# A change to a kernel

A Trainium2 kernel in raw Bass. Each change is traced through the code before it is run; then its result is given, and at the end why.

## The inputs

From the reference program:

~~~python
D_MODEL = 1024
BATCH = 1
SEQ = 256
DEPTH = 1
FOURIER_GROUPS = 4
FOURIER_GROUP_DIM = 128
D_FOURIER = FOURIER_GROUPS * FOURIER_GROUP_DIM
D_CONV = D_MODEL
CONV_WIDTH = 3
N_BRANCHES = 2
D_IN_PROJ = D_FOURIER + 3 * D_CONV + N_BRANCHES * D_MODEL
N_EXPERTS = 16
EC_CAPACITY = 2
D_EXPERT = 2048
N_MOD = 6
RMS_EPS = 1e-6
PLE_DIM = 256
EPS = 1e-6
LRU_WIDTH = 1024
LRU_BLOCKS = 8
LRU_BLOCK = LRU_WIDTH // LRU_BLOCKS
LRU_CONV = 4
LRU_C = 8.0
N_HEADS = 8
HEAD_DIM = 128
N_KV_HEADS = 2
GROUP = N_HEADS // N_KV_HEADS
ATTN_WIDTH = N_HEADS * HEAD_DIM
KV_WIDTH = N_KV_HEADS * HEAD_DIM
IDX_HEADS = 8
IDX_DIM = 64
TOPK_MAX = 256
Q_BLOCK = 128
N_BUCKETS = 32
MAX_DISTANCE = 128
D_FF = 3072
FFN_CONV = 3
IN_SPLITS = (LRU_WIDTH, LRU_WIDTH, ATTN_WIDTH, KV_WIDTH, KV_WIDTH,
             IDX_HEADS * IDX_DIM, IDX_DIM, IDX_HEADS, D_MODEL, D_MODEL)
IN_WIDTH = sum(IN_SPLITS)
DEPTH_3 = 2
N_MIXERS = 3
HEAD_DIM_3 = 64
N_HEADS_3 = D_MODEL // HEAD_DIM_3
D_FF_3 = 2816
def setup_inputs(seed=0):
    out = dict(first_inputs(seed))
    for name, value in second_inputs(seed + 1).items():
        if name != "x":
            out[name + "_2"] = value
    for name, value in third_inputs(seed + 2).items():
        if name != "x":
            out[name + "_3"] = value
    return out
def setup_inputs(seed=0):
    import zlib
    import numpy as np
    out = dict(_drawn_inputs(seed))
    spreads = {}
    factors = {'g_norm_mix': 3.415,
     'b_gate': 7.129,
     'g_norm_moe': 4.852,
     'b_router': 8.0,
     'lru_conv_b_2': 3.728,
     'lru_ba_2': 8.0,
     'lru_bx_2': 8.0,
     'q_norm_2': 7.429,
     'k_norm_2': 7.9,
     'ffn_conv_b_2': 8.0,
     'ple_norm_2': 6.779,
     'ffn1_norm_3': 8.0,
     'mix_norm_3': 8.0,
     'ffn2_norm_3': 8.0,
     'nsa_ck_pe_3': 8.0,
     'swa_sinks_3': 166.33,
     'final_norm_3': 186.408,
     'nsa_cv_pe_3': 8.0}
    for name, (base, spread) in spreads.items():
        noise = np.random.default_rng([zlib.crc32(name.encode()), seed]).standard_normal(out[name].shape)
        drawn = base * np.exp(spread * noise) if base else spread * noise
        out[name] = jnp.asarray(drawn.astype(out[name].dtype))
    for name, factor in factors.items():
        out[name] = (out[name] * factor).astype(out[name].dtype)
    return out
~~~

## The kernel

This version passes the check below. Parts that the changes do not touch are left out, as marked.

~~~python
from contextlib import ExitStack
import numpy as np
import concourse.bass as bass
from concourse import mybir
T, D = 256, 1024
P = 128
TT, DC = T // P, D // P
EPS = 1e-6
NEG = -1e30
NE, CAP, DE = 16, 32, 2048
F2, F3 = 3072, 2816
NSLOT, SLAB = 3, 4096
NCELL = 16
NB, BL, BS = 15, 32, 16
# ... lines 15 to 58 left out
    at, where, cols = 0, {}, []
# ... lines 60 to 66 left out
    def col(a):
        a = a.reshape(-1, P)
        return a.T
# ... lines 70 to 77 left out
    b_ada = v("b_ada").reshape(-1)
    parts = {"g_final": v("g_final"), "gate_m": b_ada[2 * D:3 * D],
             "gate_f": b_ada[5 * D:6 * D], "b_router": v("b_router"), "sinks": v("swa_sinks_3")}
    at, where, rows = 0, {}, []
# ... lines 82 to 87 left out
class Plan:
# ... lines 89 to 91 left out
        self.batch0, self.work0, self.slab0, self.kinds, self.times = {}, {}, {}, {}, {}
# ... lines 93 to 95 left out
    def add(self, name, kinds, frees=(), times=1, split=0):
        self.split0[name], self.split_body[name] = self.splits, split
        self.splits += split * times
        for k in range(times):
            self.split_end += [self.batches + k * len(kinds) + f + 1 for f in frees[:split]]
        self.batch0[name], self.work0[name], self.slab0[name] = self.batches, self.works, self.slabs
        self.kinds[name], self.times[name] = kinds, times
        self.slab0_body[name] = len(frees)
        for k in range(times):
            self.slab_end += [self.batches + k * len(kinds) + f + 1 for f in frees]
        self.batches += times * len(kinds)
        self.works += times * kinds.count("W")
        self.slabs += times * len(frees)
    def done(self, name, i):
        return self.batch0[name] + i + 1
    def work(self, name, i):
        return self.work0[name] + self.kinds[name][:i].count("W")
def nsa_at(m, part, i=0):
# ... lines 114 to 119 left out
def pv2_at(m, part, d=0):
# ... lines 121 to 123 left out
def swa_at(m, part, i=0):
# ... lines 125 to 132 left out
SCORE_AT = [("score", 0), ("score", 1)] + [("gate_b", i) for i in (0, 1, 3, 4, 5, 6)]
# ... lines 134 to 154 stand in the diff
    p.add("router_bias", "W")
    p.add("norm1b0", "A")
    p.add("w_o1b", "A")
# ... lines 158 to 171 stand in the diff
    p.add("experts_last", one + cells + cells + "W" + "WW" + cells + "AA")
    p.add("norm2", "WWWW")
    p.add("lru_x", "WW", [1])
    p.add("lru_x1", "WW", [1], split=1)
# ... lines 176 to 230 left out
def network(nc, dram, out, const_at, col_at, row_at):
# ... lines 232 to 235 left out
    plan = make_plan()
    ctx = ExitStack()
    def sb(name, shape):
        return ctx.enter_context(nc.sbuf_tensor(name, shape, fp32))
    twins = {}
    def twinned(name, shape):
        with nc.sbuf_tensor(name, shape, fp32) as plain:
            pass
        twins[name] = ctx.enter_context(nc.sbuf_tensor(f"{name}_r", shape, fp32r))
        return plain
    def sem(name):
        return ctx.enter_context(nc.semaphore(name))
# ... lines 248 to 250 left out
    ring = [twinned(f"ring{i}", [P, SLAB]) for i in range(NSLOT)]
# ... lines 252 to 256 left out
    HT = twinned("HT", [P, 4096])
    hT = HT[:, 2048:4096].rearrange("p (c t) -> p c t", t=T)
    AB, AC = twinned("AB", [P, 4096]), twinned("AC", [P, 4096])
    A = [twinned(f"A{i}", [P, 2048]) for i in range(9) if i not in (1, 2, 7)]
# ... lines 261 to 265 left out
    g_w_high = twins["AC"][:, 3584:3968].rearrange("p (k n) -> p k n", n=48)
    g_w_low = twins["w_nsa_gate"]
# ... lines 268 to 271 left out
    ones = sb("ones", [P, P])
# ... lines 273 to 282 left out
    c_pad = tmp[2][:, 0:256].rearrange("p (k m) -> p k m", m=32)
    def const(name, shape=None, **k):
        at, n = const_at[name]
        v = consts[:, at:at + n]
        return v.rearrange(shape, **k) if shape else v
    def col(name, i=0, n=1):
        return cols[:, col_at[name][0] + i:col_at[name][0] + i + n]
    def row(name):
        at, n = row_at[name]
        return rows[:, at:at + n]
# ... lines 293 to 297 left out
    ident = const("ident")
    fm = lambda a: a[:, :].rearrange("p (c t) -> p c t", t=T)
    junk = hT[:, :, :].rearrange("p (a c) t -> p a (c t)", a=TT)
    masks_in = A[6][:, 0:2 * TT * T]
    ss, ms, rstd = narrow(2), narrow(2), narrow(2)
    ss4, rstd_half = narrow(4), narrow(2)
# ... lines 304 to 310 stand in the diff
    uf = A[0][:, 0:1024].rearrange("p (t n) -> p t n", t=TT)
# ... lines 312 to 328 left out
    e_act, e_h, e_hT, e_y = (A[3][:, 512:1024], A[3][:, 1024:1536], A[3][:, 1536:2048], A[4][:, 0:512])
# ... lines 330 to 359 left out
    h_high, h_low = h_both[:, 0, :, :], h_both[:, 1, :, :]
    u_high, u_low = fm(twins["AB"][:, 0:2048]), fm(twins["AC"][:, 0:2048])
    h2_high, h2_low = fm(twins["AB"][:, 0:2048]), fm(twins["AB"][:, 2048:4096])
# ... lines 363 to 375 left out
    def split_areas(name, s):
# ... lines 377 to 387 left out
        if name == "w_out2":
            a, b = (("A4", "A8"), ("A5", "A6"))[s]
# ... lines 390 to 396 stand in the diff
        if name in ("nsa_out", "swa_out"):
# ... lines 398 to 409 left out
    xn_flat = xn[:, :, :].rearrange("p t d -> p (t d)")
# ... lines 411 to 419 stand in the diff
    hid = A[0][:, 0:1536].rearrange("p (f t) -> p f t", t=T)
# ... lines 421 to 458 left out
    bank_pair = [ctx.enter_context(nc.psum_tensor(f"bank_pair{i}", [P, 1024], fp32)) for i in range(2)]
    bank = [pair[:, at:at + 512] for pair in bank_pair for at in (0, 512)]
    bank += [ctx.enter_context(nc.psum_tensor(f"bank{i}", [P, 512], fp32)) for i in range(4, 8)]
    acc = [[bank[0], bank[1]], [bank[2], bank[3]]]
    products_done = sem("products_done")
    bank_copied = [sem(f"bank_copied{i}") for i in range(4)]
    slab_loaded = [sem(f"slab_loaded{i}") for i in range(NSLOT)]
    cell_loaded = [sem(f"cell_loaded{i}") for i in range(NCELL)]
# ... lines 467 to 469 left out
    ident_loaded = sem("ident_loaded")
# ... lines 471 to 473 left out
    def filled(eng, name, i, it=0):
        eng.wait_ge(products_done, plan.done(name, i) + it * len(plan.kinds[name]))
    def loaded(eng, name, s, it=0):
        n = plan.slab0[name] + s
        per_pass = plan.slab0_body[name] // NSLOT * 32 if plan.times[name] > 1 else 0
        eng.wait_ge(slab_loaded[n % NSLOT], 32 * (n // NSLOT + 1) + it * per_pass)
        return ring[n % NSLOT]
    def split_number(name, s, it=0):
        return plan.split0[name] + s + 1 + it * plan.split_body[name]
    def work_bank(name, i):
        return bank[4 + plan.work(name, i) % 4]
    def copied(eng, name, i, it=0):
        w = plan.work(name, i)
        eng.wait_ge(bank_copied[w % 4], w // 4 + 1 + it * (plan.kinds[name].count("W") // 4))
    def frees(ins, name, i):
        return ins.then_inc(bank_copied[plan.work(name, i) % 4], 1)
# ... lines 490 to 501 left out
    names = ("c_act_ready", "c_pad_ready", "mod_ready", "x_new", "squares_done", "mean_ready", "rstd_ready",
             "xn_ready", "conv_ready", "z_ready", "logit_ready", "exp_ready", "prob_ready", "mask_ready",
             "zeroed", "sel_ready", "sel_prob_ready", "xe_ready", "w_scaled", "slots_ready", "e_y_ready", "rows_out", "bias_in",
             "lam_exp_in", "lam_exp_out", "sp_ready", "ua_ready", "tanh_done", "decay_done", "mult_in",
             "mult_out", "scan_done", "lru_ready", "qk_ready", "relu_used", "att_in", "att_exp",
# ... lines 507 to 513 stand in the diff
    N_INPUTS, N_FILLS = 16 * 9, 6
# ... lines 515 to 529 left out
    def cell_ready(eng, i, pair):
        eng.wait_ge(cell_loaded[i % NCELL], 48 * pair + 16 * (i // NCELL + 1))
# ... lines 532 to 535 left out
    def _(sp):
        def k_rows(w, c0, n):
            return w[:, c0:c0 + n].rearrange("(k p) n -> p k n", p=P)
        def two_halves(slot, src, n):
            dst = ring[slot][:, 0:8 * n].rearrange("p (k n) -> p k n", k=8)
            return [(dst[:, 4 * a:4 * a + 4, :], src[:, 4 * a:4 * a + 4, :]) for a in range(2)]
# ... lines 542 to 556 left out
        def load(name, s, halves, it=0, after=None):
            n = plan.slab0[name] + s
            if 0 <= n - plan.slab0["lru_x"] < NSLOT:
                after = plan.done("experts_last", E_SIZE + L_DOWN)
            if n >= NSLOT:
                sp.wait_ge(products_done, (plan.slab_end[n - NSLOT] if after is None else after))
            for dst, src in halves:
                sp.dma_start(dst, src).then_inc(slab_loaded[n % NSLOT], 16)
        def slot(name, s):
            return (plan.slab0[name] + s) % NSLOT
# ... lines 567 to 569 left out
        def loop(name, slab):
            body = plan.slab0_body[name]
            for s in range(body):
                load(name, s, slab(s, 0))
            with sp.Fori(1, plan.times[name]) as it:
# ... lines 575 to 592 stand in the diff
            j, e = i % 24, 2 * pair + i // 24
            if j < 16:
                w = w_gate_e if j < 8 else w_up_e
# ... lines 596 to 603 stand in the diff
                return plan.batch0["experts"] + cell_batch(E_CELLS, i - NCELL) + pair * 2 * E_SIZE
            return plan.batch0["experts"] + cell_batch(E_CELLS, i + 32) + (pair - 1) * 2 * E_SIZE
        for s in (4, 5):
            for half in range(2):
                copied(sp, f"in{s}", half)
        expert_cell(0, 0)
        load("conv_out", 1, two_halves(slot("conv_out", 1), k_rows(dram("w_conv_out"), 512, 512), 512))
        dense("w_o0", dram("w_o"), 1)
# ... lines 612 to 629 stand in the diff
            expert_cell(i, 0)
        with sp.Fori(1, NE // 2 - 1) as pair:
            for i in range(48):
                sp.wait_ge(products_done, cell_used(i, pair))
                expert_cell(i, pair)
        last0 = plan.batch0["experts_last"]
        for i in range(48):
            sp.wait_ge(products_done, cell_used(i, NE // 2 - 1) if i < NCELL
# ... lines 638 to 655 left out
        def ffn_slab(name, w_up, w_down, width, f0):
            def slab(s, it):
                if s < 2:
                    return gate_up(slot(name, s), w_up, it * 512 + f0 + s * 256, width)
                return row_block_at(slot(name, s), w_down, it * 512 + f0, 4)
# ... lines 661 to 702 left out
    def _(pe):
        mm = nc.tensor.matmul
        def open_bank(name, i, it=0):
            w = plan.work(name, i)
            if w >= 4:
                pe.wait_ge(bank_copied[w % 4], w // 4 + it * (plan.kinds[name].count("W") // 4))
            return bank[4 + w % 4]
        def slab(name, s, it=0):
            return loaded(pe, name, s, it)
        def split_slab(name, s, it=0):
            number = split_number(name, s, it)
            pe.wait_ge(S["low_ready"], 2 * number - 1)
            low = twins[f"ring{(plan.slab0[name] + s) % NSLOT}"]
            areas, second, whole = split_areas(name, s), halves(name, s)[1][0], []
            def at(c, n):
                if c >= second and not whole:
                    whole.append(pe.wait_ge(S["low_ready"], 2 * number))
                start, area = [a for a in areas if a[0] <= c][-1]
                return area[:, c - start:c - start + n], low[:, c:c + n]
            return at
        def mm3(out_, lhs, rhs, start, stop):
            mm(out_, lhs[0], rhs[0], start=start, stop=False, skip_group_check=True)
            mm(out_, lhs[0], rhs[1], start=False, stop=False, skip_group_check=True)
            return mm(out_, lhs[1], rhs[0], start=False, stop=stop, skip_group_check=True)
        def h_parts(k, at=0, n=T):
            return h_high[:, k, at:at + n], h_low[:, k, at:at + n]
        def batch(ins):
            ins.then_inc(products_done, 1)
# ... lines 731 to 755 left out
        def fresh(k):
            def parts(c, at=0, n=T):
                if c % 2:
                    copied(pe, NORMS[k], c // 2)
                else:
                    pe.wait_ge(S["low_norm"], 4 * split_norm(k) + c // 2 + 1)
                return h_parts(c, at, n)
            return parts
        def rstd_row(k):
            pe.wait_ge(S["r_diag"], R_NORMS.index(k) + 1)
            mm(bank[0][:, 0:T], ones[:, :], diag[:, :, :].rearrange("p t j -> p (t j)"), start=True, stop=True)\
                .then_inc(S["r_summed"], 1)
        def feature_major(name, b0, s, src, n_k, n_f=4, stride=512, c0=0, ready=None, behind=None,
                          batches=None):
# ... lines 770 to 784 left out
        def feature_major3(name, b0, s, parts, n_k=DC, n_f=4, stride=512, src=None, between=None, inside=None):
            w = split_slab(name, s)
            for g in range(n_f // 2):
                if between and g:
                    between()
                b = open_bank(name, b0 + g if between is None or g == 0 else Q_AT[name][b0 + g])
                for f in range(2):
                    for k in range(n_k):
                        rhs = parts(k) if g + f == 0 or src is None else src(k)
                        last = mm3(b[:, f * T:(f + 1) * T], w(k * stride + (2 * g + f) * P, P), rhs,
                                   k == 0, k == n_k - 1)
                    if inside and g and f == 0:
                        inside()
                batch(last)
# ... lines 799 to 805 left out
        def to_acc3(name, s, high, low, h=None, ts=range(TT), ready=None):
            w = split_slab(name, s)
            for t in ts:
                tile = slice(t * P, (t + 1) * P)
                for k in range(DC):
                    if ready and t == ts[0]:
                        ready(k)
                    last = mm3(acc[t][s if h is None else h][:, :], (high[:, k, tile], low[:, k, tile]), w(512 * k, 512),
                               k == 0, k == DC - 1)
# ... lines 815 to 851 stand in the diff
        for g in range(4):
            b = open_bank("dft_a", g)
            for t in range(TT):
                last = mm(b[:, :], uf[:, t, g * P:(g + 1) * P], dft_seq[:, t, :], start=(t == 0), stop=(t == 1))
            batch(last)
        all_copied("dft_a", range(4))
        for i in range(2):
            b = open_bank("dft_b", i)
            for j in range(2):
                mm(b[:, j * T:(j + 1) * T], const("dft_cos"), dft_v[:, 2 * i + j, 0:T], start=True, stop=False)
# ... lines 862 to 877 stand in the diff
        to_acc3("w_o0", 0, z_high, z_low, 0, ready=z_ready)
        to_acc3("w_o1", 0, z_high, z_low, 1, (0,))
# ... lines 880 to 907 left out
        pe.wait_ge(S["xT_first"], 2)
# ... lines 909 to 915 left out
        for t in range(TT):
            for h in range(2):
                mm(acc[t][h][:, :], zeros[:, 0:P], zeros[:, :], start=True, stop=False, skip_group_check=True)
        pe.wait_ge(S["prob_ready"], 1)
        b = open_bank("probsT", 0)
# ... lines 921 to 928 stand in the diff
        b = open_bank("maskT", 0)
        for t in range(TT):
            last = nc.tensor.transpose(b[:, t * NE:(t + 1) * NE], mask[:, t * P:(t + 1) * P], ident[0:NE, 0:NE])
        batch(last)
        copied(pe, "maskT", 0)
        b = open_bank("slots", 0)
# ... lines 935 to 941 stand in the diff
                b = open_bank(name, i + half, it)
# ... lines 943 to 947 left out
        def expert(name, pos, pair, it, i_hT, i_down, last_one):
            at, e = E_SIZE * pos, 2 * pair + pos
            for part in range(2):
# ... lines 951 to 953 left out
                for k in range(DC):
                    w = cell_ready(pe, 24 * pos + 8 * part + k, pair)
                    for j in range(4):
                        last = mm(b[32 * j:32 * j + 32, :], xe_now[:, k, :], w[:, 512 * j:512 * j + 512],
                                  start=(k == 0), stop=(k == DC - 1), tile_position=(0, 32 * j),
                                  skip_group_check=True)
# ... lines 960 to 968 left out
            else:
                for t in range(TT):
                    for h in range(2):
                        mm(acc[t][h][:, :], ident, x[:, t, 512 * h:512 * h + 512], start=False, stop=False,
                           skip_group_check=True)
# ... lines 974 to 982 stand in the diff
            b = open_bank(name, at + i_down, it)
            for m in range(4):
                for hh in range(2):
                    w = cell_ready(pe, 24 * pos + 16 + 2 * m + hh, pair)
                    for qq in range(2):
                        q = 2 * hh + qq
                        for half in range(2):
                            j = 32 * (2 * half + qq)
                            last = mm(b[j:j + 32, :], e_hT[:, q * P + 32 * m:q * P + 32 * m + 32],
                                      w[:, qq * D + 512 * half:qq * D + 512 * half + 512],
                                      start=(m == 0 and hh == 0), stop=(m == 3 and hh == 1),
                                      tile_position=(0, j), skip_group_check=True)
# ... lines 995 to 997 left out
            for half in range(2):
                for t in range(TT):
                    last = mm(acc[t][half][:, :], scat_now[64 * half:64 * half + 64, t * P:(t + 1) * P],
                              e_y[64 * half:64 * half + 64, :], start=False, stop=last_one,
                              tile_position=(64 * half, 0), skip_group_check=True)
# ... lines 1003 to 1009 stand in the diff
        expert("experts_last", 0, NE // 2 - 1, 0, E_HT, E_DOWN, False)
        expert("experts_last", 1, NE // 2 - 1, 0, L_HT, L_DOWN, True)
        raw_normT(2, "norm2")
        def h_ready(k):
            if k % 2:
                copied(pe, "norm2", k // 2)
            else:
                pe.wait_ge(S["h_even"], k // 2 + 1)
        def h2_parts(k, at=0, n=T):
            return h2_high[:, k, at:at + n], h2_low[:, k, at:at + n]
        def h2_fresh(k):
            if k % 2 == 0:
                pe.wait_ge(S["h2_split"], k // 2 + 1)
# ... lines 1023 to 1066 left out
        def indexer(i):
            t, m = i // 4, i % 4
            if i >= 2:
                pe.wait_ge(S["relu_done"], i - 1)
# ... lines 1071 to 1414 left out
    def _(act):
        run = nc.scalar.activation
        def copy_out(name, i, dst, n=512, scale=1.0, rows_=P, it=0):
            filled(act, name, i, it)
            frees(run(dst, work_bank(name, i)[0:rows_, 0:n], ACT.Copy, scale=scale), name, i)
# ... lines 1420 to 1428 left out
        def raw_norm(k, name, gain):
            part_squares(k, 0)
            for g in range(4):
                filled(act, name, g)
                for c in range(2):
                    i = 2 * g + c
                    ins = run(h_high[:, i, :], work_bank(name, g)[:, c * T:(c + 1) * T], ACT.Identity,
                              scale=gain[:, i:i + 1])
                ins.then_inc(S["high_norm"], 1)
            part_squares(k, 1)
        def copy_rstd_row(k):
            n = R_NORMS.index(k)
            act.wait_ge(S["r_summed"], n + 1)
            run(r_row[:, :], bank[0][:, 0:T], ACT.Copy).then_inc(S["r_row_ready"], 1)
        def high(name, s, it=0):
            j = split_number(name, s) - 1
            if plan.times[name] == 1 and j >= 2 and not name.startswith("ffn") \
                    and name not in ("attn_out", "w_out2"):
                act.wait_ge(products_done, plan.split_end[j - 2])
            w = loaded(act, name, s, it)
            for at, area in halves(name, s):
                run(area[:, :], w[:, at:at + area.shape[1]], ACT.Copy).then_inc(S["high_ready"], 1)
# ... lines 1451 to 1454 left out
            frees(ins, name, i)
# ... lines 1456 to 1478 stand in the diff
        for g in range(4):
            copy_out("dft_a", g, dft_v[:, g, :])
        for i in range(2):
            filled(act, "dft_b", i)
            run(y_high[:, 2 * i:2 * i + 2, :].rearrange("p g t -> p (g t)"), work_bank("dft_b", i)[:, :],
                ACT.Copy).then_inc(S["y_high"], 1)
        for s in range(10):
# ... lines 1486 to 1491 left out
            for half in range(2):
                if s < 4:
                    at = 4 * (s % 2) + 2 * half
                    dst = (f_v, f_b)[s // 2][:, at:at + 2, :]
                    copy_out(f"in{s}", half, dst.rearrange("p g t -> p (g t)"))
                if s >= 6:
                    i = 2 * (s - 6) + half
# ... lines 1499 to 1508 stand in the diff
        part_squares(1, 0)
        for g in range(2):
            copy_out("norm1a", g, xT[:, 2 * g:2 * g + 2, :].rearrange("p c t -> p (c t)"))
        for t in range(TT):
# ... lines 1513 to 1515 left out
            if t == 0:
                filled(act, "norm1b0", 0)
                for g in range(2):
                    run(xT[:, 4 + 2 * g:6 + 2 * g, 0:P],
                        work_bank("norm1b", g)[:, :].rearrange("p (c t) -> p c t", c=2)[:, :, 0:P], ACT.Copy)\
# ... lines 1521 to 1528 stand in the diff
            filled(act, name, at + 7, it)
            frees(run(e_act, work_bank(name, at + 7)[:, :], ACT.Silu), name, at + 7)
            copy_out(name, at + E_SCAT, scat_now, n=T, it=it)
# ... lines 1532 to 1540 left out
        for h in range(2):
            for t in range(TT):
                p = TT * h + t
                act.wait_ge(S["x_new"], x_parts(2, p + 1))
                part = slice(512 * h, 512 * h + 512)
# ... lines 1546 to 1550 left out
        for i in range(4):
            two_ = slice(2 * i, 2 * i + 2)
            act.wait_ge(S["h_scaled"], i + 1)
            run(h2_high[:, two_, :], hT[:, two_, :], ACT.Copy).then_inc(S["h2_high"], 1)
# ... lines 1555 to 1692 left out
        def ffn3(n, k, before=None, i=0):
# ... lines 1694 to 1755 left out
        for m in range(8):
# ... lines 1757 to 1768 left out
            run(o_high[:, m, :], work_bank("nsa_heads", nsa_at(m, "out"))[:, 0:T], ACT.Copy).then_inc(S["o_high"], 1)
# ... lines 1770 to 1779 left out
        for t in range(TT):
            ins = run(v4[:, t, :], work_bank("swa_kv", 0)[:, T + t * P:T + (t + 1) * P], ACT.Identity,
                      scale=rstd[:, t:t + 1])
# ... lines 1783 to 1789 left out
        def swa_high(m):
            filled(act, "swa_heads", swa_at(m, "out"))
            run(o_high[:, m, :], work_bank("swa_heads", swa_at(m, "out"))[:, 0:T], ACT.Copy).then_inc(S["o_high"], 1)
        for i in range(4):
            if i == 3:
                swa_exps(0)
            copy_out("swa_q", Q_AT["swa_q"][i], q3[:, 2 * i:2 * i + 2, :].rearrange("p g t -> p (g t)"),
                     scale=64 ** -0.5)
# ... lines 1798 to 1813 left out
    def _(pool):
        pool.dma_start(cols[:, :], dram("cols")).then_inc(cols_loaded, 16)
        fills = [(c_pad[:, :, :], 0.0), (ones[:, :], 1.0), (ones_mean[:, :], 1.0 / P), (zeros[:, :], 0.0),
                 (neg_half[:, :], -0.5), (eps_col[:, :], EPS)]
# ... lines 1818 to 1824 stand in the diff
        def rsqrt(k):
# ... lines 1826 to 1831 left out
        pool.dma_start(consts[:, P:n_const], dram("consts")[:, P:n_const]).then_inc(tables_loaded, 16)
# ... lines 1833 to 1840 left out
        for dst, src in loads:
# ... lines 1842 to 1852 left out
        src = bass.AP(tensor=skew.tensor, offset=T - 1 - P, ap=[[8 * 512 - 1, P], [512, 8], [1, T]])
# ... lines 1854 to 1859 left out
        pool.dma_start(row("gate_m"), wide(dram("final_norm"), 0, P)).then_inc(S["final_row_in"], 16)
# ... lines 1861 to 1863 left out
    def _(dve):
# ... lines 1865 to 1879 left out
        def low(name, s, it=0, which=(0, 1)):
            slot = (plan.slab0[name] + s) % NSLOT
            for half in which:
                at, area = halves(name, s)[half]
                dve.wait_ge(S["high_ready"], 2 * split_number(name, s, it) - 1 + half)
                part = slice(at, at + area.shape[1])
                v.tensor_tensor(twins[f"ring{slot}"][:, part], ring[slot][:, part], area[:, :].bitcast(fp32),
                                      ALU.subtract).then_inc(S["low_ready"], 1)
        def low_norm(k, name, gain):
            for i in range(DC):
# ... lines 1890 to 1896 left out
                else:
                    ins.then_inc(S["low_norm"], 1)
        def rstd_diag(k):
# ... lines 1900 to 1903 left out
            ins.then_inc(S["r_diag"], 1)
        def rstd_row_in(k):
            dve.wait_ge(S["r_row_ready"], R_NORMS.index(k) + 1)
# ... lines 1907 to 1922 left out
        dve.wait_ge(S["c_act_ready"], 1)
# ... lines 1924 to 1953 stand in the diff
            frees(v.tensor_tensor(y_low[:, two, :].rearrange("p g t -> p (g t)"), work_bank("dft_b", i)[:, :],
                                  y_high[:, two, :].rearrange("p g t -> p (g t)").bitcast(fp32), ALU.subtract),
                  "dft_b", i)
        for s in range(8):
# ... lines 1958 to 1983 left out
            if s == 7:
                for c in range(DC):
                    ins = v.scalar_tensor_tensor(f_bc[:, c, 0:T - 1], f_cv[:, c, 1:T], col("w_conv", 2 * DC + c),
# ... lines 1987 to 2001 stand in the diff
        for i in range(4):
            filled(dve, "fourier_out", i)
            two = slice(2 * i, 2 * i + 2)
            frees(v.tensor_tensor(f_z[:, two, :].rearrange("p c t -> p (c t)"), work_bank("fourier_out", i)[:, :],
# ... lines 2006 to 2008 left out
        for i in range(4):
            filled(dve, "conv_out", i)
            if i >= 2:
                dve.wait_ge(S["z_ready"], i - 1)
            two = slice(2 * i, 2 * i + 2)
            frees(v.tensor_tensor(tmp[i % 2][:, :], work_bank("conv_out", i)[:, :],
                                  f_gb[:, two, :].rearrange("p c t -> p (c t)"), ALU.mult), "conv_out", i)
# ... lines 2016 to 2021 left out
            v.tensor_tensor(z_low[:, two, :].rearrange("p c t -> p (c t)"), z, zh.bitcast(fp32), ALU.subtract)\
                .then_inc(S["z_ready"], 1)
            if i == 0:
# ... lines 2025 to 2032 stand in the diff
            v.tensor_tensor(dst, w_router[:, :, :], wide(by.rearrange("p (k a) -> p k a", a=1), 2, NE), ALU.mult)\
                .then_inc(S["w_scaled"], 1)
        def add_gated(t, h, gate):
            part = slice(512 * h, 512 * h + 512)
# ... lines 2037 to 2072 left out
        src = probT
# ... lines 2074 to 2120 left out
        def expert(name, pos, pair, it):
# ... lines 2122 to 2124 left out
            product(name, pos, it)
# ... lines 2126 to 2136 stand in the diff
        link(ins)
        lam = col("lru_lambda_2", 0, 8)
# ... lines 2139 to 2167 left out
        for k in range(DC):
# ... lines 2169 to 2173 left out
            else:
                ins.then_inc(S["h_even"], 1)
# ... lines 2176 to 2183 left out
        ins.then_inc(S["r_diag"], 1)
# ... lines 2185 to 2188 left out
        for i in range(4):
            two = slice(2 * i, 2 * i + 2)
            v.tensor_tensor(hT[:, two, :], h_raw[:, two, :], r_two, ALU.mult).then_inc(S["h_scaled"], 1)
        for i in range(4):
            two = slice(2 * i, 2 * i + 2)
            dve.wait_ge(S["h2_high"], i + 1)
            v.tensor_tensor(h2_low[:, two, :], hT[:, two, :], h2_high[:, two, :].bitcast(fp32), ALU.subtract)\
                .then_inc(S["h2_split"], 1)
        low("lru_x1", 0)
        for t in range(TT):
            v.tensor_scalar(x[:, t, :], x[:, t, :], rstd4[:, t:t + 1], None, ALU.mult).then_inc(S["x_scaled"], 1)
# ... lines 2200 to 2497 left out
        for half in range(2):
# ... lines 2499 to 2506 left out
        for i, (src, pe_) in enumerate(((kp, "nsa_ck_pe_3"), (vp, "nsa_cv_pe_3"))):
# ... lines 2508 to 2592 left out
        for half in range(2):
# ... lines 2594 to 2630 left out
            v.scalar_tensor_tensor(xn[:, t, :], x[:, t, :], rstd[:, t:t + 1], row("gate_m"), ALU.mult, ALU.mult)\
# ... lines 2632 to 2662 left out
~~~

## The check

Each version is built for the chip and then run in the instruction-level simulator with its race detector on. The run must end, and the outputs must be finite and agree with the reference within bounds. A version can fail by a data race, a semaphore race, a deadlock, NaN or inf, wrong values, a read of memory that it has not written, or a refusal by the build. The simulator fills memory that was never written with NaN and refuses most reads of bytes that still belong to an earlier tile.

## Change 1, to the kernel above

~~~diff
--- before.py
+++ after.py
@@ -134,21 +134,22 @@
 GATE_B_AT = (2, 7, 8, 9)
 def make_plan():
     p = Plan()
-    for m in range(4):
-        p.add(f"mod{m}a", "W", [0])
-        p.add(f"mod{m}b", "W")
-        if m == 1:
+    for s in range(4):
+        p.add(f"mod0_{s}", "A" if s else "W", [0])
+        if s == 2:
             p.add("norm0", "AAAA")
-    p.add("uf", "WW", [1], split=1)
+    p.add("mod0", "W")
+    p.add("uf", "WW", [1])
     p.add("dft_a", "WWWW")
     p.add("dft_b", "WW")
     for s in range(10):
         p.add(f"in{s}", "WW", [1], split=1)
-        p.add(*((f"mod{4 + s // 2}a", "W", [0]) if s % 2 == 0 else (f"mod{4 + s // 2}b", "W")))
+        if s < 8:
+            p.add(f"mod{1 + s // 4}_{s % 4}", "A", [0])
+        if s in (4, 8):
+            p.add(f"mod{s // 4}", "WWW")
     p.add("fourier_out", "WWWW", [3], split=1)
-    p.add("mod9a", "W", [0])
     p.add("conv_out", "WWWW", [1, 3], split=2)
-    p.add("mod9b", "W")
     p.add("w_o0", "A", [0], split=1)
     p.add("w_o1", "A", [5], split=1)
     p.add("norm1a", "WW")
@@ -158,14 +159,10 @@
     p.add("norm1b", "WW")
     p.add("router", "WW")
     p.add("probsT", "W")
-    p.add("mod10a", "W", [0])
-    p.add("mod11a", "W", [0])
     p.add("bias_row", "W")
     p.add("maskT", "W")
     p.add("slots", "W")
-    p.add("mod10b", "W")
     p.add("gather0", "WW")
-    p.add("mod11b", "W")
     cells = "A" * 7 + "W"
     one = cells + cells + "W" + "WW" + "WW" + cells + "A"
     p.add("experts", one + one, times=NE // 2 - 1)
@@ -304,7 +301,7 @@
     sg4, ms4, rstd4 = narrow(4), narrow(4), narrow(4)
     c_act = narrow(8)
     mod_part = tmp[3]
-    mod_part_late = A[4][:, 1088:1600]
+    pick_rows = ident.rearrange("p (j m) -> p j m", m=32)[:, :, 0]
     gate_rows = A[4][:, 1088:1600]
     modc = narrow(48)
     g_mix, g_moe = narrow(8), narrow(8)
@@ -390,7 +387,7 @@
             return [(0, t_[a]), (2048, t_[b])]
         if name == "swa_kv":
             return [(0, t_["AB"][:, 0:2048])]
-        if name in ("uf", "fourier_out", "conv_out", "w_o0", "w_o1") or name.startswith("in"):
+        if name in ("fourier_out", "conv_out", "w_o0", "w_o1") or name.startswith("in"):
             if (plan.split0[name] + s) % 2 == 0:
                 return [(0, t_["AB"])]
             return [(0, twins["xn"][:, :, :].rearrange("p t d -> p (t d)")), (2048, t_["A8"])]
@@ -411,9 +408,10 @@
     root = [xn_flat[:, 512 * i:512 * i + 512] for i in range(4)] + [tmp[2]]
     w_o_areas = [[AB[:, 0:2048], AB[:, 2048:4096]] if len(split_areas(f"w_o{h}", 0)) == 1 else [xn_flat, A[8][:, :]]
                  for h in range(2)]
-    ring_cells = [ring[plan.slab0[name] % NSLOT][:, at:at + 2048]
-                  for name in ("w_o1", "mod10a", "mod11a") for at in (0, 2048)]
-    cell = [A[2], A[0], A[5], A[1], A[6]] + w_o_areas[0] + w_o_areas[1] + [A[7]] + ring_cells
+    ring_cells = [[ring[(plan.slab0[name] + s) % NSLOT][:, at:at + 2048] for at in (0, 2048)]
+                  for name, s in (("conv_out", 1), ("w_o0", 0), ("w_o1", 0))]
+    cell = [A[2], A[0], A[5]] + ring_cells[0] + [A[1], A[6]] + w_o_areas[0] + ring_cells[1] + w_o_areas[1] \
+        + [A[7]] + ring_cells[2]
     assert len(cell) == NCELL
     def hidden_tiles(n):
         return (F2 + n * F3) // P
@@ -507,7 +505,7 @@
              "att_ready", "merged_ready", "merged_whole", "lru_whole", "o2_high", "conv_in", "gelu_done", "rope_ready", "final_row_in", "high_ready",
              "low_ready", "high_norm", "h0_split", "y_high", "o_high", "hid_whole", "hid_split", "cmp_x_ready", "cmp_in",
              "cmp_exp", "cmp_ready", "max3_ready", "exp3_done", "masks16_ready", "p3_ready", "out_ready",
-             "out_stored", "low_norm", "x_scaled", "h_even", "relu_done", "h0_copied", "h_scaled", "h2_high", "h2_split", "xT_first", "r_diag", "r_summed", "r_row_ready", "rope_table", "ple_gated", "g_w_high", "g_w_low")
+             "out_stored", "low_norm", "x_scaled", "h_even", "relu_done", "h0_copied", "h_scaled", "h2_high", "h2_split", "xT_first", "r_diag", "r_summed", "r_row_ready", "rope_table", "ple_gated", "g_w_high", "g_w_low", "mod_copied", "h0_high")
     S = {n: sem(n) for n in names}
     NORMS = ["norm0", "norm1", "g_final", "norm2", "norm3", "norm4", "ffnorm0", "nsa_norm", "ffnorm1",
              "ffnorm2", "swa_norm", "ffnorm3", "final"]
@@ -575,18 +573,20 @@
                 for s in range(body):
                     n = plan.slab0[name] + body + s
                     load(name, s, slab(s, it), after=plan.slab_end[n - NSLOT] + (it - 1) * len(plan.kinds[name]))
-        def modulation(m):
-            load(f"mod{m}a", 0, two_halves(slot(f"mod{m}a", 0), k_rows(dram("w_ada"), 512 * m, 512), 512))
-        for m in range(4):
-            modulation(m)
+        def modulation(g, s):
+            name, w = f"mod{g}_{s}", dram("w_ada")
+            dst = ring[slot(name, 0)][:, :].rearrange("p (k n) -> p k n", k=2)
+            load(name, 0, [(dst[:, a, :], w[(2 * s + a) * P:(2 * s + a + 1) * P, 2048 * g:2048 * g + 2048])
+                           for a in range(2)])
+        for s in range(4):
+            modulation(0, s)
         w_in = dram("w_in")
         dense("uf", w_in, 1)
         for s in range(10):
             dense(f"in{s}", w_in, 1, 512 + 512 * s)
-            if s % 2 == 0:
-                modulation(4 + s // 2)
+            if s < 8:
+                modulation(1 + s // 4, s % 4)
         load("fourier_out", 0, row_block(slot("fourier_out", 0), dram("w_fourier"), 0, 4))
-        modulation(9)
         load("conv_out", 0, two_halves(slot("conv_out", 0), k_rows(dram("w_conv_out"), 0, 512), 512))
         w_gate_e, w_up_e, w_down_e = dram("w_gate_e"), dram("w_up_e"), dram("w_down_e")
         def expert_cell(i, pair):
@@ -596,8 +596,8 @@
                 src = w[bass.ds(e * D + (j % 8) * P, P), :]
                 dst = cell[i % NCELL][:, :]
             else:
-                src = w_down_e[bass.ds(e * DE + (j - 16) * 256, 256), :].rearrange("(k p) n -> p k n", p=P)
-                dst = cell[i % NCELL][:, :].rearrange("p (k n) -> p k n", k=2)
+                src = w_down_e[bass.ds(e * DE + (j - 16) * 256, 256), :].rearrange("(p k) n -> p (k n)", p=P)
+                dst = cell[i % NCELL][:, :]
             sp.dma_start(dst, src).then_inc(cell_loaded[i % NCELL], 16)
         def cell_used(i, pair):
             if i >= NCELL:
@@ -612,18 +612,13 @@
         dense("w_o1", dram("w_o"), 1, 512)
         for i in range(4):
             copied(sp, "fourier_out", i)
-        for i in (1, 2):
-            expert_cell(i, 0)
-        modulation(10)
-        sp.wait_ge(S["z_ready"], 4)
-        for i in (3, 4):
-            expert_cell(i, 0)
-        modulation(11)
-        for i in range(5, NCELL):
-            if i in (5, 7):
-                sp.wait_ge(products_done, plan.done("w_o0" if i == 5 else "w_o1b", 0))
-            if i in (12, 14):
-                sp.wait_ge(products_done, plan.done(f"mod{10 + (i - 12) // 2}a", 0))
+        for i in range(1, NCELL):
+            if i == 3:
+                sp.wait_ge(products_done, plan.done("conv_out", 3))
+            if i == 5:
+                sp.wait_ge(S["z_ready"], 4)
+            if i in (7, 11):
+                sp.wait_ge(products_done, plan.done("w_o0" if i == 7 else "w_o1b", 0))
             expert_cell(i, 0)
         for i in range(NCELL, 48):
             sp.wait_ge(products_done, cell_used(i, 0))
@@ -815,37 +810,44 @@
             batch(last)
         pe.wait_ge(fills_done, N_FILLS)
         pe.wait_ge(S["c_pad_ready"], 1)
-        def modulation(m):
-            w = slab(f"mod{m}a", 0)
-            b = open_bank(f"mod{m}a", 0)
-            for k in range(DC):
-                j = 32 * (k % 4)
-                last = mm(b[j:j + 32, :], c_pad[:, k, :], w[:, 512 * k:512 * k + 512], start=(k < 4),
-                          stop=(k >= 4), tile_position=(0, j), skip_group_check=True)
+        mod_bank = [open_bank("mod0_0", 0), bank[0], bank[1]]
+        def modulation(g, s):
+            w = slab(f"mod{g}_{s}", 0)
+            for a in range(2):
+                k = 2 * s + a
+                for j in range(4):
+                    at = 2048 * a + 512 * j
+                    last = mm(mod_bank[g][32 * j:32 * j + 32, :], c_pad[:, k, :], w[:, at:at + 512], start=(k == 0),
+                              stop=(k == DC - 1), tile_position=(0, 32 * j), skip_group_check=True)
             batch(last)
-        def modulation_sum(m):
-            copied(pe, f"mod{m}a", 0)
-            b = open_bank(f"mod{m}b", 0)
-            if m // 2 in (2, 5):
-                part = mod_part_late if m == 11 else mod_part
-                last = mm(b[:, :], ones[:, :], part[:, :], start=True, stop=True)
+        def modulation_sum(g):
+            if g:
+                pe.wait_ge(S["mod_copied"], g)
             else:
-                for c in range(4):
-                    last = mm(b[:, c:c + 1], mod_part[:, c * P:(c + 1) * P], ones[:, 0:1],
-                              start=True, stop=True)
+                copied(pe, "mod0_0", 0)
+            b = open_bank(f"mod{g}", 0)
+            for c in range(4):
+                last = mm(b[:, 4 * c:4 * c + 4], mod_part[:, c * P:(c + 1) * P], pick_rows, start=True, stop=True)
             batch(last)
-        for m in range(4):
-            modulation(m)
-            modulation_sum(m)
-            if m == 1:
+            for h in range(2 if g else 0):
+                j = 32 * (h if g == 1 else 2 + h)
+                b = open_bank(f"mod{g}", 1 + h)
+                batch(mm(b[:, :], ones[j:j + 32, :], mod_part[j:j + 32, :], start=True, stop=True,
+                         tile_position=(j, 0), skip_group_check=True))
+        for s in range(4):
+            modulation(0, s)
+            if s == 2:
                 first_normT()
-        w = split_slab("uf", 0)
+        pe.wait_ge(ident_loaded, 16)
+        modulation_sum(0)
+        w = slab("uf", 0)
         for t in range(TT):
             b = open_bank("uf", t)
             for k in range(DC):
                 if t == 0 and k % 2 == 0:
-                    pe.wait_ge(S["h0_split"], k // 2 + 1)
-                last = mm3(b[:, :], h_parts(k, t * P, P), w(512 * k, 512), k == 0, k == DC - 1)
+                    pe.wait_ge(S["h0_copied"], k // 2 + 1)
+                last = mm(b[:, :], hT[:, k, t * P:(t + 1) * P], w[:, 512 * k:512 * k + 512], start=(k == 0),
+                          stop=(k == DC - 1))
             batch(last)
         all_copied("uf", range(2))
         pe.wait_ge(tables_loaded, 16)
@@ -862,16 +864,21 @@
                 last = mm(b[:, j * T:(j + 1) * T], const("dft_sin"), dft_v[:, 2 * i + j, T:2 * T],
                           start=False, stop=True)
             batch(last)
+        def h0_fresh(k):
+            if k % 2 == 0:
+                pe.wait_ge(S["h0_split"], k // 2 + 1)
+            return h_parts(k)
         for s in range(10):
-            feature_major3(f"in{s}", 0, 0, h_parts)
-            (modulation if s % 2 == 0 else modulation_sum)(4 + s // 2)
+            feature_major3(f"in{s}", 0, 0, h_parts if s else h0_fresh, src=h_parts)
+            if s < 8:
+                modulation(1 + s // 4, s % 4)
+            if s in (4, 8):
+                modulation_sum(s // 4)
         all_copied("dft_b", range(2))
         feature_major3("fourier_out", 0, 0, lambda k: (y_high[:, k, :], y_low[:, k, :]), 4, n_f=8, stride=D)
-        modulation(9)
         pe.wait_ge(S["conv_ready"], 1)
         for s in range(2):
             feature_major3("conv_out", 2 * s, s, lambda k: (bc_high[:, k, :], bc_low[:, k, :]))
-        modulation_sum(9)
         def z_ready(k):
             if k % 2 == 0:
                 pe.wait_ge(S["z_ready"], k // 2 + 1)
@@ -921,8 +928,6 @@
         for t in range(TT):
             last = nc.tensor.transpose(b[0:NE, t * P:(t + 1) * P], prob[:, t, :], ident)
         batch(last)
-        modulation(10)
-        modulation(11)
         b = open_bank("bias_row", 0)
         batch(mm(b[0:8, :], rel_in[:, :], const("buckets")[0:32, :], start=True, stop=True))
         pe.wait_ge(S["mask_ready"], 1)
@@ -935,7 +940,6 @@
         mm(b[:, 0:NE], const("tri"), maskT[:, 0, :], start=True, stop=True)
         mm(b[:, NE:2 * NE], ones[:, :], maskT[:, 0, :], start=True, stop=False)
         batch(mm(b[:, NE:2 * NE], const("tri"), maskT[:, 1, :], start=False, stop=True))
-        modulation_sum(10)
         def gather(name, i, n, it):
             pe.wait_ge(S["sel_ready"], n)
             for half in range(2):
@@ -974,9 +978,9 @@
             copied(pe, name, at + E_UP, it)
             for half in range(2):
                 b = open_bank(name, at + i_hT + half, it)
+                pair_rows = e_h[:, 2 * half * P:(2 * half + 2) * P].rearrange("p (f q) -> p q f", q=2)
                 for q in range(2):
-                    last = nc.tensor.transpose(b[:, q * P:(q + 1) * P],
-                                               e_h[:, (2 * half + q) * P:(2 * half + q + 1) * P], ident)
+                    last = nc.tensor.transpose(b[:, q * P:(q + 1) * P], pair_rows[:, q, :], ident)
                 batch(last)
             for half in range(2):
                 copied(pe, name, at + i_hT + half, it)
@@ -1003,7 +1007,6 @@
                 if last_one or half:
                     batch(last)
         gather("gather0", 0, 1, 0)
-        modulation_sum(11)
         with pe.Fori(0, NE // 2 - 1) as pair:
             for pos in range(2):
                 expert("experts", pos, pair, pair, E_HT, E_DOWN, False)
@@ -1456,23 +1459,24 @@
         act.wait_ge(cols_loaded, 16)
         act.wait_ge(fills_done, N_FILLS)
         run(c_act, col("c", 0, 8), ACT.Silu).then_inc(S["c_act_ready"], 1)
-        def modulation(m):
-            copy_out(f"mod{m}a", 0, (mod_part_late if m == 11 else mod_part)[:, :])
-        modulation(0)
         act.wait_ge(x_loaded, 16)
         squares(0)
-        for m in range(1, 4):
-            modulation(m)
-        high("uf", 0)
+        filled(act, "mod0_3", 0)
+        frees(run(mod_part[:, :], work_bank("mod0_0", 0)[:, :], ACT.Copy), "mod0_0", 0)
+        def modulation(g):
+            filled(act, f"mod{g}_3", 0)
+            run(mod_part[:, :], bank[g - 1][:, :], ACT.Copy).then_inc(S["mod_copied"], 1)
         act.wait_ge(S["mod_ready"], 1)
         for g in range(4):
             filled(act, "norm0", g)
             for c in range(2):
                 k = 2 * g + c
-                for dst in (hT[:, k, :], h_high[:, k, :]):
-                    ins = run(dst, bank[g][:, c * T:(c + 1) * T], ACT.Identity,
-                              scale=g_mix[:, k:k + 1], bias=modc[:, k:k + 1])
+                ins = run(hT[:, k, :], bank[g][:, c * T:(c + 1) * T], ACT.Identity,
+                          scale=g_mix[:, k:k + 1], bias=modc[:, k:k + 1])
             ins.then_inc(S["h0_copied"], 1)
+        for g in range(4):
+            act.wait_ge(S["h0_copied"], g + 1)
+            run(h_high[:, 2 * g:2 * g + 2, :], hT[:, 2 * g:2 * g + 2, :], ACT.Copy).then_inc(S["h0_high"], 1)
         high("in0", 0)
         for t in range(TT):
             copy_out("uf", t, uf[:, t, :])
@@ -1499,10 +1503,9 @@
                     dst = (f_ga, f_gb)[i // 4]
                     two(f"in{s}", half, lambda f, b: run(dst[:, 2 * (i % 4) + f, :], b, ACT.Sigmoid,
                                                          bias=col("b_gate", 2 * i + f)))
-            if s % 2 == 0:
-                modulation(4 + s // 2)
+            if s in (3, 7):
+                modulation(1 + s // 4)
         high("conv_out", 0)
-        modulation(9)
         high("conv_out", 1)
         high("w_o0", 0)
         high("w_o1", 0)
@@ -1521,8 +1524,6 @@
                         .then_inc(S["xT_first"], 1)
         act.wait_ge(S["logit_ready"], 1)
         run(logit[:, :, :], logit[:, :, :], ACT.Exp).then_inc(S["exp_ready"], 1)
-        modulation(10)
-        modulation(11)
         copy_out("bias_row", 0, bias_row, rows_=8)
         def expert(name, pos, it, i_hT, i_down):
             at = E_SIZE * pos
@@ -1818,7 +1819,7 @@
         assert len(fills) == N_FILLS
         for dst, v in fills:
             nc.gpsimd.memset(dst, v).then_inc(fills_done, 1)
-        loaded(pool, "mod0a", 0)
+        loaded(pool, "mod0_0", 0)
         pool.dma_start(x[:, :, :], dram("x").rearrange("(t p) d -> p t d", p=P)).then_inc(x_loaded, 16)
         pool.dma_start(consts[:, 0:P], dram("consts")[:, 0:P]).then_inc(ident_loaded, 16)
         pool.wait_ge(fills_done, N_FILLS)
@@ -1924,30 +1925,30 @@
         v.tensor_copy(c_pad[:, :, 0:1], c_act[:, :].rearrange("p (k a) -> p k a", a=1)).then_inc(S["c_pad_ready"], 1)
         dve.wait_ge(ident_loaded, 16)
         normalise(0)
-        def modulation(m):
-            name, i = f"mod{m}b", 0
-            filled(dve, name, i)
-            b = work_bank(name, i)
-            if m // 2 in (2, 5):
-                dst = row("gate_m" if m < 6 else "gate_f")[:, (m % 2) * 512:(m % 2) * 512 + 512]
-                frees(v.tensor_tensor(dst, b[:, :], dst, ALU.add), name, i)
-            else:
-                frees(v.tensor_tensor(modc[:, 4 * m:4 * m + 4], b[:, 0:4], col("b_ada", 4 * m, 4), ALU.add), name, i)
-        def modulated_gain(dst, ms_, scale_at, g):
-            for m in ms_:
-                copied(dve, f"mod{m}b", 0)
+        def modulation(g, j0, n):
+            name, at = f"mod{g}", 16 * g + 4 * j0
+            filled(dve, name, 0)
+            by_chunk = work_bank(name, 0)[:, 0:16].rearrange("p (c j) -> p j c", j=4)[:, j0:j0 + n, :]
+            frees(v.tensor_tensor(modc[:, at:at + 4 * n].rearrange("p (j c) -> p j c", c=4), by_chunk,
+                                  col("b_ada", at, 4 * n).rearrange("p (j c) -> p j c", c=4), ALU.add), name, 0)
+            for h in range(2 if g else 0):
+                filled(dve, name, 1 + h)
+                dst = row("gate_m" if g == 1 else "gate_f")[:, 512 * h:512 * h + 512]
+                frees(v.tensor_tensor(dst, work_bank(name, 1 + h)[:, :], dst, ALU.add), name, 1 + h)
+        def modulated_gain(dst, groups, scale_at, g):
+            for m in groups:
+                copied(dve, f"mod{m}", 0)
             v.scalar_tensor_tensor(dst, modc[:, scale_at:scale_at + 8], 1.0, col(g, 0, 8), ALU.add, ALU.mult)\
                 .then_inc(S["mod_ready"], 1)
-        for m in range(4):
-            modulation(m)
-        modulated_gain(g_mix, range(4), 8, "g_norm_mix")
-        low("uf", 0)
+        modulation(0, 0, 4)
+        modulated_gain(g_mix, (0,), 8, "g_norm_mix")
+        low("in0", 0)
+        filled(dve, "uf", 1)
         for g in range(4):
-            dve.wait_ge(S["h0_copied"], g + 1)
+            dve.wait_ge(S["h0_high"], g + 1)
             two = slice(2 * g, 2 * g + 2)
             v.tensor_tensor(h_low[:, two, :], hT[:, two, :], h_high[:, two, :].bitcast(fp32), ALU.subtract)\
                 .then_inc(S["h0_split"], 1)
-        low("in0", 0)
         for i in range(2):
             dve.wait_ge(S["y_high"], i + 1)
             two = slice(2 * i, 2 * i + 2)
@@ -1987,15 +1988,19 @@
                                                  f_bc[:, c, 0:T - 1], ALU.mult, ALU.add)
                 link(ins)
                 link(v.tensor_tensor(f_bc[:, :, :], f_bc[:, :, :], f_b[:, :, :], ALU.mult))
-            if s % 2:
-                modulation(4 + s // 2)
+            if s == 4:
+                modulation(1, 2, 2)
         low("in9", 0)
         link(v.tensor_copy(bc_high[:, :, :], f_bc[:, :, :]))
         v.tensor_tensor(bc_low[:, :, :], f_bc[:, :, :], bc_high[:, :, :].bitcast(fp32), ALU.subtract)\
             .then_inc(S["conv_ready"], 1)
         low("fourier_out", 0)
         dve.wait_ge(S["conv_ready"], 1)
-        modulation(8)
+        modulation(2, 0, 2)
+        modulated_gain(g_moe, (1, 2), 32, "g_norm_moe")
+        for g in (1, 2):
+            for h in range(2):
+                copied(dve, f"mod{g}", 1 + h)
         for s in range(6, 10):
             for half in range(2):
                 copied(dve, f"in{s}", half)
@@ -2025,8 +2030,6 @@
                 low("conv_out", 1)
             if i == 1:
                 low("w_o0", 0)
-        modulation(9)
-        modulated_gain(g_moe, range(4, 10), 32, "g_norm_moe")
         low("w_o1", 0)
         dve.wait_ge(S["mod_ready"], 2)
         for dst, by in ((w_scaled, g_moe), (w_shifted, modc[:, 24:32])):
@@ -2126,11 +2129,7 @@
             stage(name, E_SIZE * pos + E_GATHER, it)
             scaled_out(name, E_SIZE * pos + E_DOWN, it)
         select(0)
-        modulation(10)
         stage("gather0", 0, 0)
-        modulation(11)
-        for m in (10, 11):
-            copied(dve, f"mod{m}b", 0)
         for half in range(2):
             part = slice(64 * half, 64 * half + 64)
             ins = v.tensor_copy(gate_rows[part, :], row("gate_f")[part, 512 * half:512 * half + 512])
~~~

### Trace

**1. Hunks in order.**
- Plan: `mod0_0..3`, `mod0`, `mod1_*`, `mod2_*` replace twelve a/b pairs. `uf` loses its split. `mod10*` and `mod11*` go.
- Names: `pick_rows` is a strided view of `ident`; `mod_part_late` goes.
- `split_areas`: `uf` is dropped, so the AB versus xn/A8 parity shifts.
- `cell`: the order of 16 cells and their ring slots changes.
- Semaphores: `mod_copied` and `h0_high` are added.
- SP: `w_ada` comes as [128, 2048] row blocks, `w_down_e` rows are paired, and the cell waits change.
- PE: modulation accumulates in work bank 4, `bank[0]` and `bank[1]`; `uf` is plain fp32; `h0_fresh` is added; expert transposes use step 2.
- ACT: `mod_part` copies, then `hT` first and `h_high` from it.
- Pool: waits on `mod0_0`.
- DVE: new `modulation`, a wait on `uf`, and earlier gains.

**2. Do plan batches match PE order?** The plan gives mod0_0, mod0_1, mod0_2, norm0 (4), mod0_3, mod0, uf (2). PE calls `first_normT()` at `s == 2`, then `modulation(0, 3)`, `modulation_sum(0)` and uf. At s=4 both sides give in4, mod2_0, mod1 (three batches, one plus two gate rows). At s=8 both give in8, mod2 (three). They agree.

**3. Work numbers.** mod0_0 is 0, mod0 is 1, uf 2-3, dft_a 4-7, dft_b 8-9, in0..in4 10-19, mod1 20-22, in5..in8 23-30, mod2 31-33, in9 34-35, fourier_out 36-39, conv_out 40-43. norm1a starts at 44; before it started at 56. Both are 0 mod 4, and the four W entries removed afterwards keep that residue. Work 0 is freed once, by ACT after `filled(act, "mod0_3", 0)`.

**4. Modulation values.** `c_pad[:, k, :]` has 32 columns with only column 0 nonzero, so `mod_part[32j, n]` is column 2048g + 512j + n and the other rows are zero. `pick_rows` holds identity columns 0, 32, 64 and 96, so output column 4c+j is that value at n = 128c+p. DVE reads `"p (c j) -> p j c"` into `modc[16g+4j+c]`. Group 1 with j0=2 fills 24..31, and group 2 with j0=0 fills 32..39, as `w_shifted` and `modulated_gain(..., 32, ...)` need. gate_m (2048..3071) is group 1, j=0,1; gate_f (5120..6143) is group 2, j=2,3, matching `2 + h`. The indices are right.

**5. Is the accumulation legal?** `start=(k == 0)` is issued once for each column tile 32j. The Trainium skill (PSUM) says the start clears a bank × quadrant, so the four groups are independent, and different column tiles may share a bank. The K=32 gate matmuls at row tiles 0/32 and 64/96 write separate work banks. Row tile 96 is among the starts that the Trainium skill's TensorE page allows.

**6. Does `bank[0]` collide with norm0?** PE writes it first after in0. in0 needs `h0_split` 4, which needs `h0_high` 4, which ACT issues after its own waits on `h0_copied`, behind the norm0 reads. ACT reads `bank[0]` after mod1_3 and `bank[1]` after mod2_3. The next writer of `bank[0]` is w_o0 and of `bank[1]` w_o1, both after `pe.wait_ge(S["mod_copied"], g)` with g=2. While ACT reads `bank[0]`, PE's modulation adds only to `bank[1]`. `mod_part` is overwritten after `filled` on mod1_3 and mod2_3, each later than the preceding sum. Ordered.

**7. hT and its halves.** PE's uf waits for `h0_copied` k//2+1 before chunk k. ACT reads `hT` for `h_high` after waiting for its own increment. Could `h_low` share bytes with `hT`? Even if so, DVE writes only after `filled(dve, "uf", 1)` and `h0_high`, so both readers are finished. in0's first pass waits through `h0_fresh`; the later passes follow it.

**8. Can in0 or uf deadlock?** DVE's `low("in0", 0)` needs ACT's high, which follows the h0_high copies and needs only `mod_ready` and norm0 before them. uf opens works 2 and 3 without a wait. in0's slab 5 waits for mod0_2. All progress.

**9. Middle trip, s=4.** ACT waits for mod1_3 after in3; PE issues it right after in3. PE's sum then opens works 20-22, needing 16, 17 and 18. Work 18 is in4 half 0, whose release lies in omitted lines. ACT's printed branches copy s<4 and s>=6, so in4 falls to DVE, whose `modulation(1, 2, 2)` closes that trip's body. in5 half 1 is work 24 and needs work 20, freed there. No printed cycle.

**10. Last trip.** in9 half 1 is work 35 and needs mod2's work 31. DVE frees that only after `low("fourier_out", 0)`. Does ACT copy in9 before making fourier_out's high part? That would be a cycle. No such call is printed after the ACT loop, where `high("conv_out", 0)` follows directly, so it sits in the omitted lines above `for half`. It waits for `split_end[8]`, in8, and for slab 23, which waits for mod2_3. Neither depends on in9. DVE waits for in9's copies only after `modulation(2, 0, 2)`. Closed on that placement.

**11. Split parity.** in0 is now 0 (AB), in1 is 1 (xn/A8), fourier_out 10, conv_out 11 and 12, w_o0 13 (xn/A8), w_o1 14 (AB). `high` waits for `split_end[j - 2]`, the last user of the same area. `w_o_areas` tests `len(...) == 1`, so it follows the swap. in1's write to xn follows norm0's transposes. AB now holds in0 weights during the DFT; where `dft_v` lies is left out, so its separation from AB cannot be shown from printed lines.

**12. Slabs and cells.** mod0 is 0-3, uf 4, in0/mod1_0 5/6 through in7/mod2_3 19/20, in8 21, in9 22, fourier_out 23, conv_out 24-25, w_o0 26, w_o1 27, lru_x 28. Slots for conv_out 1, w_o0 and w_o1 are 1, 2, 0: distinct. Cells 3,4 wait for conv_out 3. Cells 5,6 wait for `z_ready` 4. Cells 7-10 (xn, A8, slot 2) wait for w_o0. Cells 11-15 (AB, A7, slot 0) wait for w_o1b, the last use of both the AB high part and slot 0. The list counts 3+2+2+2+2+2+1+2 = 16. lru_x keeps slab number 28.

**13. Expert permutation.** The down cell now puts row (2m+hh)·256 + 2p+qq on partition p at block qq. The transpose takes `e_h` column 256·half + 2f+q into block q. With half=hh and q=qq these agree, so only the summing order changes. The source k and n dims are contiguous, so `(k n)` merges.

**14. Removed work.** The late modulations go with their ACT, DVE and SP counterparts. gate_f is complete before `gate_rows` reads it, by `copied(dve, f"mod{g}", 1 + h)`. `mod_ready` still reaches 2 before its wait. DVE's gate adds have one PSUM input each.

**15. Weighing.** No fault follows from printed lines. The riskiest new access is the in-place-capable `h_low` write beside the plain uf matmuls, closed by `filled(dve, "uf", 1)`. What remains open is the hidden home of `dft_v` relative to AB and the hidden in4 release. The forecast is a pass.

Verdict before the run: it passes the check (chance of passing: 80 in 100).

### Result

The version passed the check. It also gave the right result on a Trainium2 chip.

## Why change 1 passed

A near version deadlocked:

~~~text
DeadlockException: Deadlock detected!
simulate(): machine quiescent with 54 timeline(s) still parked — deadlock:
  core 0 I-11123: parked on SemWait { wait: SyncWait { sync_type: semaphore, id: 100, ant_name: Some("products_done"), wait_mode: sem_ge_imm, wait_value: Some(12), wait_reg: None }, receive_overhead_ns: 8 }
  core 0 I-12580: parked on SemWait { wait: SyncWait { sync_type: semaphore, id: 136, ant_name: Some("mean_ready"), wait_mode: sem_ge_imm, wait_value: Some(2), wait_reg: None }, receive_overhead_ns: 35 }
[cut]
~~~

From that version to this one:

~~~diff
--- before.py
+++ after.py
@@ -822,5 +822,8 @@
             batch(last)
         def modulation_sum(g):
-            pe.wait_ge(S["mod_copied"], g + 1)
+            if g:
+                pe.wait_ge(S["mod_copied"], g)
+            else:
+                copied(pe, "mod0_0", 0)
             b = open_bank(f"mod{g}", 0)
             for c in range(4):
@@ -1460,5 +1463,5 @@
         squares(0)
         filled(act, "mod0_3", 0)
-        run(mod_part[:, :], work_bank("mod0_0", 0)[:, :], ACT.Copy).then_inc(S["mod_copied"], 1)
+        frees(run(mod_part[:, :], work_bank("mod0_0", 0)[:, :], ACT.Copy), "mod0_0", 0)
         def modulation(g):
             filled(act, f"mod{g}_3", 0)
~~~

The easiest break is the work-bank count. `p.add(f"mod0_{s}", "A" if s else "W", [0])` makes `mod0_0` work 0, in `bank[4]`. `open_bank` for work w >= 4 waits for `bank_copied[w % 4]` to reach `w // 4`, so every "W" batch needs exactly one `frees`. This rule comes from the code. `dft_a` group 0 is work 4 (mod0_0 is 0, mod0 is 1, uf 2 and 3) and needs `bank_copied[0]` at 1. The only increment that can bring it there is ACT's `frees(run(mod_part[:, :], work_bank("mod0_0", 0)[:, :], ACT.Copy), "mod0_0", 0)`, and PE's sum waits on the same count through `copied(pe, "mod0_0", 0)`.

The near version signalled this copy on `mod_copied` instead. `modulation_sum(0)` and `uf` could still run, but PE would stop at the open of work 4. Batches then end at 11: three modulations, four norm0, mod0_3, mod0 and two uf. Batch 12 is `dft_a` group 0, and the message shows I-11123 parked on `products_done` at 12, likely ACT's `copy_out("dft_a", 0, ...)`. The `mean_ready` wait is likely downstream. Groups 1 and 2 accumulate in `bank[0]` and `bank[1]`, outside the work count, so their `mod_copied` waits at 1 and 2 are right.

The trace in hindsight. The forecast was right. Step 3 decided it: "Work 0 is freed once, by ACT" is the invariant that the near version broke, though the step did not carry it to `dft_a` work 4 and its wait for `bank_copied[0]`. Step 15 named the `h_low` write as the riskiest access instead; `filled(dve, "uf", 1)` does order it after the uf reads. The recounts hold: norm1a at work 44, formerly 56; slabs 23 and 28; 16 cells. Steps 9, 10 and 11 rested on left-out lines: the in4 release, the place of fourier_out's high part, and the home of `dft_v`. The pass, with the right result on the chip, settles these doubts for this version.

To carry over. When a change moves an accumulation between counted work banks and fixed banks, check that each batch still marked "W" has exactly one `frees`, and follow the count to the next work number that uses the same bank.
